# A change to a kernel

A Trainium2 kernel in Tile for eight cores. Each change is traced through the code before it is run; then its result is given, and at the end why.

## The inputs

From the reference program:

~~~python
D_MODEL = 1024
BATCH = 1
SEQ = 256
DEPTH = 2
MLSTM_HEADS = 4
MLSTM_QK_DIM = 64
MLSTM_V_DIM = 128
MLSTM_CONV = 4
MLSTM_CHUNK = 64
DSA_HEADS = 8
DSA_HEAD_DIM = 64
DSA_LATENT = 128
IDX_HEADS = 8
IDX_DIM = 32
IDX_TOPK_MAX = 256
QUERY_BLOCK = 128
REL_BUCKETS = 32
REL_MAX_DIST = 128
D_FF = 2816
N_EXPERTS = 8
TOP_K = 2
D_FF_EXPERT = 3584
MOE_BLOCK = 256
N_DENSE = (DEPTH + 1) // 2
N_MOE = DEPTH // 2
DN_ALPHA = (2 * DEPTH) ** 0.25
DN_BETA = (8 * DEPTH) ** -0.25
LN_EPS = 1e-5
A_QK = 2 * MLSTM_HEADS * MLSTM_QK_DIM
A_V = MLSTM_HEADS * MLSTM_V_DIM
A_GATE = 2 * MLSTM_HEADS
B_Q = DSA_HEADS * DSA_HEAD_DIM
I_Q = IDX_HEADS * IDX_DIM
PROJ_SIZES = (A_QK, A_V, A_V, A_GATE, B_Q, DSA_LATENT, I_Q, IDX_DIM, IDX_HEADS, D_MODEL, D_MODEL)
D_IN_PROJ = sum(PROJ_SIZES)
kernel_name = 'hybrid_mlstm_dsa_moe_deepnorm'
_drawn_inputs = setup_float32
def setup_float32(seed: int = 0) -> dict:
    key = jax.random.key(0)
    ks = jax.random.split(key, 24)
    nrm = lambda k, shape, sc: jax.random.normal(k, shape, jnp.float32) * sc
    D = D_MODEL
    gate_bias = jnp.stack([nrm(ks[3], (DEPTH, MLSTM_HEADS), 0.1),
                           3.0 + nrm(ks[4], (DEPTH, MLSTM_HEADS), 0.5)], axis=1)
    return {
        'x': nrm(ks[0], (BATCH, SEQ, D), 1.0),
        'w_in': nrm(ks[1], (DEPTH, D, D_IN_PROJ), D ** -0.5),
        'mlstm_conv_w': nrm(ks[2], (DEPTH, MLSTM_CONV, A_QK), MLSTM_CONV ** -0.5),
        'mlstm_gate_bias': gate_bias,
        'mlstm_norm_g': 1.0 + nrm(ks[5], (DEPTH, A_V), 0.02),
        'dsa_kv_norm_g': 1.0 + nrm(ks[6], (DEPTH, DSA_LATENT), 0.02),
        'dsa_w_uk': nrm(ks[7], (DEPTH, DSA_HEADS, DSA_HEAD_DIM, DSA_LATENT), DSA_HEAD_DIM ** -0.5),
        'dsa_w_uv': nrm(ks[8], (DEPTH, DSA_HEADS, DSA_LATENT, DSA_HEAD_DIM), DSA_LATENT ** -0.5),
        'rel_bias': nrm(ks[9], (REL_BUCKETS, DSA_HEADS), 0.5),
        'w_branch_a': nrm(ks[10], (DEPTH, A_V, D), A_V ** -0.5 * DN_BETA),
        'w_branch_b': nrm(ks[11], (DEPTH, B_Q, D), B_Q ** -0.5 * DN_BETA),
        'w_out': nrm(ks[12], (DEPTH, D, D), D ** -0.5 * DN_BETA),
        'ln_g': 1.0 + nrm(ks[13], (DEPTH, 2, D), 0.02),
        'ln_b': nrm(ks[14], (DEPTH, 2, D), 0.02),
        'dense_w_gate': nrm(ks[15], (N_DENSE, D, D_FF), D ** -0.5),
        'dense_w_up': nrm(ks[16], (N_DENSE, D, D_FF), D ** -0.5),
        'dense_w_down': nrm(ks[17], (N_DENSE, D_FF, D), D_FF ** -0.5 * DN_BETA),
        'router_w': nrm(ks[18], (N_MOE, D, N_EXPERTS), D ** -0.5),
        'expert_w_gate': nrm(ks[19], (N_MOE, N_EXPERTS, D, D_FF_EXPERT), D ** -0.5),
        'expert_w_up': nrm(ks[20], (N_MOE, N_EXPERTS, D, D_FF_EXPERT), D ** -0.5),
        'expert_w_down': nrm(ks[21], (N_MOE, N_EXPERTS, D_FF_EXPERT, D), D_FF_EXPERT ** -0.5 * DN_BETA),
    }
def setup_float32(seed=0):
    import zlib
    import numpy as np
    out = dict(_drawn_inputs(seed))
    spreads = {}
    factors = {'mlstm_norm_g': 8.0, 'dsa_kv_norm_g': 8.0, 'rel_bias': 2.688}
    for name, (base, spread) in spreads.items():
        noise = np.random.default_rng([zlib.crc32(name.encode()), seed]).standard_normal(out[name].shape)
        drawn = base * np.exp(spread * noise) if base else spread * noise
        out[name] = __import__('jax').numpy.asarray(drawn.astype(out[name].dtype))
    for name, factor in factors.items():
        out[name] = (out[name] * factor).astype(out[name].dtype)
    return out
def setup_inputs():
    return {k: jnp.asarray(v).astype(jnp.bfloat16) for k, v in setup_float32(0).items()}
~~~

## The kernel

This version passes the check below. Parts that the changes do not touch are left out, as marked.

~~~python
import math
import numpy as np
import ml_dtypes
from concourse import mybir
import concourse.bass as bass
from concourse.kernels.custom_comms.mesh import tile_mesh_einops_device, tile_mesh_allgather_device, tile_mesh_reducescatter_device, tile_mesh_alltoall_device
F32 = mybir.dt.float32
F32R = mybir.dt.float32r
BF = mybir.dt.bfloat16
U32 = mybir.dt.uint32
ACT = mybir.ActivationFunctionType
ALU = mybir.AluOpType
AX = mybir.AxisListType
C8 = ("core_a", "core_b", "hbm")
G = [list(range(8))]
ALPHA = (2 * 2) ** 0.25
EPS = 1e-5
# ... lines 18 to 20 left out
CAP = 112
# ... lines 22 to 37 left out
def _bucket_onehot():
    d = np.arange(512, dtype=np.int64)
    dist = 255 - d
    dd = np.maximum(dist, 0)
    lr = (np.log(np.maximum(dd, 1).astype(np.float32) / np.float32(16)) / np.float32(math.log(8.0))).astype(np.float32)
    large = np.minimum(16 + (lr * np.float32(16)).astype(np.int32), 31)
    bk = np.where(dd < 16, dd, large)
# ... lines 45 to 51 left out
def kernel(tc, ins, outs):
    nc = tc.nc
    bf = ml_dtypes.bfloat16
    pid = nc.partition_id()
# ... lines 56 to 62 left out
    cb = np.concatenate([ident_np, bmask.reshape(128, 256), flip_np], 1).astype(bf)
# ... lines 64 to 90 left out
    st = contextlib.ExitStack()
    with st:
        cp = st.enter_context(tc.sbuf_pool(name="const", bufs=1))
        lw = st.enter_context(tc.sbuf_pool(name="lw", bufs=1))
        xp = st.enter_context(tc.sbuf_pool(name="xp", bufs=1))
        wk = st.enter_context(tc.sbuf_pool(name="wk", bufs=1))
# ... lines 97 to 100 left out
        def PS(name="ps", dt=F32, tag="ps"):
            return pp.tile([128, 512 if dt == F32 else 1024], dt, name=tag, tag=tag, bufs={"ps": 6, "pt": 2}[tag])
        def W(shape, dt, name, bufs=1):
            return wk.tile(shape, dt, name=name, tag=name, bufs=bufs)
        def gate_on(d_, after):
            if after is not None:
                tc.add_manual_dep(d_.ins, after.ins.name, mybir.DependencyInfo(mybir.DependencyClass.Sync, mybir.DependencyReason.DATA), reason="prefetch pacing")
            return d_
        def order(i_, d_):
            tc.add_manual_dep(i_.ins, d_.ins.name, mybir.DependencyInfo(mybir.DependencyClass.NoSync, mybir.DependencyReason.DATA), reason="order")
        wz = cp.tile([128, 512], BF, name="wz")
        nc.vector.memset(wz[:], 0.0)
        def warm(k, tag="pt"):
            ps = PS(tag=tag)
            for _ in range(k):
                nc.tensor.matmul(ps[:], lhsT=wz[:, 0:128], rhs=wz[:], start=True, stop=True)
        sched = contextlib.ExitStack()
        sched.enter_context(tc.manual_schedule(engines={PE}))
# ... lines 119 to 133 left out
        identb = cbs[:, 0:128]
# ... lines 135 to 140 left out
        identf = cfs[:, 0:128]
        ONES = cfs[:, 128:256]
        UPPER = cfs[:, 256:384]
        AVG = cfs[:, 384:512]
        SUP = cms[:, 0:128]
        IOTA = cms[:, 128:384]
        IOTA8 = cms[0:32, 384:392]
# ... lines 148 to 153 left out
        def load_layer(l, w, part, after=None, first=None, part2=None):
            def dma(**kw):
                return gate_on(nc.sync.dma_start(**kw), after)
            win = ins["w_in"][l].rearrange("(k p) c -> p k c", p=128)
            def ld(nm, shape, src):
                t = lw.tile(shape, BF, name=nm, tag=nm, bufs=1)
                dma(out=t[:], in_=src)
                w[nm] = t
                return t
            if part == 0:
                ld("wi", [128, 8, 296], win[:, :, O_BC + 128:O_BC + 424])
                if first is not None:
                    first()
            elif part == 1:
                tv = lw.tile([128, 8, 258], BF, name="wt", tag="wt")
                w["wt"] = tv
                wif = lw.tile([128, 8, 8], BF, name="wif", tag="wif")
                dma(out=wif[:], in_=win[:, :, O_IF:O_IF + 8])
                dma(out=tv[:, :, 0:128], in_=win[:, :, bass.ds(head * 128 + O_V, 128)])
                dma(out=tv[:, :, 128:256], in_=win[:, :, O_BC:O_BC + 128])
                nc.gpsimd.tensor_copy(tv[:, :, 256:257], wif[:, :, bass.ds(head, 1)])
                nc.gpsimd.tensor_copy(tv[:, :, 257:258], wif[:, :, bass.ds(head + 4, 1)])
            else:
                if part2 != "rest":
                    tq = lw.tile([128, 8, 128], BF, name="wqk", tag="wqk")
                    w["wqk"] = tq
                    dma(out=tq[:, :, 0:64], in_=win[:, :, bass.ds(head * 64, 64)])
                    dma(out=tq[:, :, 64:128], in_=win[:, :, bass.ds(head * 64 + 256, 64)])
                if part2 == "qk":
                    return
                ld("wbq", [128, 8, 64], win[:, :, bass.ds(pid * 64 + O_BQ, 64)])
                ld("wuk", [64, 128], ins["dsa_w_uk"][l, 0])
                ld("wo", [128, 8, 128], win[:, :, bass.ds(head * 128 + O_O, 128)])
                ld("wga", [128, 8, 128], win[:, :, bass.ds(pid * 128 + O_GA, 128)])
                ld("wgb", [128, 8, 128], win[:, :, bass.ds(pid * 128 + O_GB, 128)])
                ld("wuv", [128, 64], ins["dsa_w_uv"][l, 0])
                ld("wba", [128, 4, 128], ins["w_branch_a"][l].rearrange("(h p) c -> p h c", p=128))
                ld("wbb", [64, 8, 128], ins["w_branch_b"][l].rearrange("(h p) c -> p h c", p=64))
        def load_wout(l, t=None, qs=range(4), after=None):
            if t is None:
                t = ring.tile([128, 8, 1024], BF, name="wout", tag="wout")
            src = ins["w_out"][l].rearrange("(k p) d -> p k d", p=128)
# ... lines 196 to 198 left out
        def make_ik4(w):
            ik4 = lw.tile([128, 8, 4, 32], BF, name="ik4", tag="ik4")
            for j in range(4):
                (nc.gpsimd if j % 2 else nc.vector).tensor_copy(ik4[:, :, j, :], w["wi"][:, :, 256:288])
            w["ik4"] = ik4
# ... lines 204 to 212 left out
        load_layer(0, L, 0, first=first_)
        load_layer(0, L, 2, part2="qk")
        load_layer(0, L, 1)
        load_layer(0, L, 2, part2="rest")
        nc.gpsimd.dma_start(out=vec[64:72, :].rearrange("(l j) (s c) -> (l j) s c", l=2, s=2),
                            in_=ins["mlstm_conv_w"].rearrange("l j (s h c) -> (l j) s h c", s=2, h=4)[:, :, bass.ds(head, 1), :].rearrange("a s o c -> a s (o c)"))
# ... lines 219 to 224 left out
        for b in range(2):
            for k4 in range(2):
                ps = PS("ps", BF)
                for k in range(4):
                    kt = k4 * 4 + k
                    nc.tensor.transpose(ps[:, k * 128:(k + 1) * 128], xn[:, b, kt * 128:(kt + 1) * 128], identb)
                dst = xT[:, b * 128:(b + 1) * 128, k4 * 4:(k4 + 1) * 4]
                src = ps[:, 0:512].rearrange("p (k t) -> p t k", k=4)
                if k4 == 0:
                    nc.vector.tensor_copy(dst, src)
                else:
                    nc.scalar.activation(dst, src, ACT.Copy)
        warm(4)
        make_ik4(L)
        gbf = cp.tile([128, 4], F32, name="gbf")
        nc.gpsimd.tensor_copy(gbf[:], gb[:])
        epst = cp.tile([128, 4], F32, name="epst")
        nc.gpsimd.memset(epst[:, 0:2], EPS)
        nc.gpsimd.memset(epst[:, 2:4], -0.5)
        mhalf = cp.tile([128, 32], F32, name="mhalf")
        nc.gpsimd.memset(mhalf[:], -0.5)
        onesb = cp.tile([1, 128], F32, name="ones1")
        nc.gpsimd.memset(onesb[:], 1.0)
# ... lines 248 to 253 stand in the diff
        hank = cp.tile([128, 2, 256], BF, name="hank")
        dgcs = {}
        bvds = []
        def tables():
            psv = PS("ps", BF)
            nc.tensor.transpose(psv[:, 0:76], vec[:], identb[0:76, 0:76])
            nc.scalar.activation(vecT[:, 0:72], psv[:, 0:72], ACT.Copy)
            nc.scalar.activation(vecT[:, 72:74], psv[:, 72:74], ACT.Copy, scale=0.5)
            nc.scalar.activation(vecT[:, 74:76], psv[:, 74:76], ACT.Copy)
# ... lines 263 to 265 left out
            nc.scalar.activation(bvr[:], psb[0:1, :], ACT.Copy)
            bvd = dp.tile([512], BF, name="bvd")
            nc.scalar.dma_start(out=bvd[:], in_=bvr[:])
            bvds.append(bvd)
        def hankel():
            bvd = bvds[0]
            for b in range(2):
                base = bvd[128 - 128 * b:]
                src = bass.AP(tensor=base.tensor, offset=base.offset, ap=[[1, 128], [1, 256]])
                nc.scalar.dma_start(out=hank[:, b, :], in_=src)
        def make_dgc(l, after):
            dgc = lw.tile([128, 4, 128], F32R, name="dgc", tag="dgc")
            for j in range(4):
                c = 64 + l * 4 + j
                gate_on(nc.gpsimd.tensor_scalar(dgc[:, j, :], identf, vecT[:, c:c + 1], None, ALU.mult), after)
# ... lines 281 to 283 left out
        dd = ring.tile([128, 3, 1024], BF, name="dd", tag="s1")
        load_wout(0, wout, range(1))
        rw = cp.tile([128, 8, 8], BF, name="rw")
        def load_gu(a_, nm_, after):
                gate_on(nc.sync.dma_start(out=dgu[:, a_], in_=ins[nm_][0].rearrange("(k p) f -> p k f", p=128)), after)
        def load_down(after):
            for d_ in (
                nc.sync.dma_start(out=dd[:, 0:2, :], in_=ins["dense_w_down"][0, 0:256, :].rearrange("(f p) d -> p f d", p=128)),
                nc.sync.dma_start(out=dd[0:96, 2, :], in_=ins["dense_w_down"][0, 256:352, :]),
            ):
                gate_on(d_, after)
        def rpow(out, in_):
            n = out.shape[1]
            nc.gpsimd.tensor_tensor(out, in_, epst[:, 0:n], ALU.add)
            nc.gpsimd.tensor_tensor(out, out, epst[:, 2:2 + n], ALU.pow)
        def rhs_all(x, kt):
            return x[:, :, kt]
        def lhs_blk(x, kt, b):
            return x[:, b * 128:(b + 1) * 128, kt]
        e_g = ins["expert_w_gate"][0, 0].rearrange("(k p) f -> p k f", p=128)
        e_u = ins["expert_w_up"][0, 0].rearrange("(k p) f -> p k f", p=128)
        e_d = ins["expert_w_down"][0, 0].rearrange("(c f p) d -> p c f d", p=128, f=2)
        SLOTS = ["s2", "s3", "s4", "s5", "s0", "s1", ((lw, "wi", 2368), (lw, "wt", 2064), (wk, "evac1", 2048)), "wout"]
        chunks = []
# ... lines 308 to 313 stand in the diff
                c, q = divmod(n_piece[0], 3)
                if c >= N_CH:
                    return
                n_piece[0] += 1
                if q == 0:
                    chunks.append([])
                tag = SLOTS[c % len(SLOTS)]
                if isinstance(tag, str):
                    if q == 0:
                        big = ring.tile([128, 3, 2048], BF, name="chunk", tag=tag)
                        chunks[c] = [big[:, i, :] for i in range(3)]
                    t = chunks[c][q]
                else:
                    pool, nm, pad = tag[q]
                    t = pool.tile([128, pad], BF, name="piece", tag=nm)[:, 0:2048]
                    chunks[c].append(t)
                if q < 2:
                    d_ = nc.sync.dma_start(out=t.rearrange("p (k f) -> p k f", k=8), in_=(e_g, e_u)[q][:, :, c * 256:(c + 1) * 256])
                else:
                    d_ = nc.sync.dma_start(out=t.rearrange("p (f d) -> p f d", f=2), in_=e_d[:, c])
                gate_on(d_, after)
        def mixer(l, w, X, hp, wout, mid=lambda a: None):
            with tc.manual_schedule(engines={mybir.EngineType.Activation}):
                return mixer_(l, w, X, hp, wout, mid)
        def mixer_(l, w, X, hp, wout, mid):
            xh = X[0]
            nX = len(X)
# ... lines 341 to 350 left out
            with hi_():
                for s in range(nX):
                    f_ = nc.vector.tensor_copy(own[:, s, :, :], X[s][:, bass.ds(pid * 32, 32), :])
# ... lines 354 to 393 left out
                for r in range(8):
                    src = psc[0:32, 0:256] if r == 0 else sc[:]
# ... lines 396 to 409 left out
            uq = W([128, 260], F32R, "uq")
# ... lines 411 to 482 left out
            i_ = nc.gpsimd.tensor_tensor(th[:], th[:], cvx[:], ALU.mult)
# ... lines 484 to 486 left out
            with hi_():
                pst = PS("ps", BF)
# ... lines 489 to 496 left out
            da = W([128, 2, 128], F32, "da")
# ... lines 498 to 511 left out
            with hi_():
                P = W([128, 2, 256], F32, "P")
# ... lines 514 to 517 left out
                for b in range(2):
                    nk = 128 * (b + 1)
                    for kb in range(b + 1):
                        f_ = nc.tensor.matmul(psL[b][:, kb * 128:(kb + 1) * 128], lhsT=selA[:].rearrange("p r q k -> p (r q) k")[:, b * 128:(b + 1) * 128, kb], rhs=identb, start=False, stop=(kb == b))
# ... lines 522 to 568 left out
            nc.gpsimd.tensor_tensor(emt[:], Mn[:, 1:2], Bc[:, bass.ds(half, 1)], ALU.subtract)
            nc.scalar.activation(emt[:], emt[:], ACT.Exp)
            to = W([128, 128], F32, "to")
            nc.scalar.activation(to[:], pso[:, bass.ds(half * 128, 128)], ACT.Tanh, scale=0.5)
            nc.gpsimd.tensor_scalar(to[:], to[:], 1.0, vecT[:, 72 + l:73 + l], ALU.add, ALU.mult)
            with hi_():
                if not hp:
                    warm(2)
# ... lines 577 to 580 left out
                ol = wk.tile([128, 256], RX, name="ol", tag="ol")
                nc.scalar.activation(ol[:], psO[:, 0:256], ACT.Copy)
            sw = wk.tile([128, 2, 128], RX, name="sw", tag="sw")
            with hi_():
                nc.vector.tensor_tensor(sw[:], wT[:], psS[:, 0:256].rearrange("p (k t) -> p k t", k=2), ALU.mult)
            if not hp:
                warm(1)
            psn = PS()
            for kb in range(2):
                nc.tensor.matmul(psn[:, 0:129], lhsT=sw[:, kb, :], rhs=va[:, kb, :], start=(kb == 0), stop=(kb == 1))
            ns = W([128, 4], F32, "ns")
            bs = W([128, 6], F32, "bs")
            mv = W([128, 2], F32, "mv")
            nc.vector.bn_stats(bs[:], psn[:, 0:128])
            nc.vector.tensor_scalar(ns[:, 3:4], psn[:, 128:129], emt[:], None, ALU.max)
            nc.vector.scalar_tensor_tensor(ns[:, 0:1], psn[:, 128:129], -1.0, ns[:, 3:4], ALU.mult, ALU.max)
            nc.vector.bn_aggr(mv[:], bs[:])
# ... lines 598 to 604 stand in the diff
                nc.tensor.matmul(psy[0:64, 0:256], lhsT=wuv[:], rhs=ol[:], start=True, stop=True)
                ybs = wk.tile([64, nS, 256], BF, name="ybs", tag="ybs")
                nc.scalar.activation(ybs[:, 0, :], psy[0:64, 0:256], ACT.Copy)
                if hp:
                    nc.vector.tensor_tensor(ybs[:, 1, :], psy[0:64, 0:256], ybs[:, 0, :], ALU.subtract)
                ybA = wk.tile([64, 8, nS, 256], BF, name="ybA", tag="ybA")
                tile_mesh_allgather_device(tc, ybA[:], ybs[:], "R p s t -> S p R s t", replica_groups=G)
# ... lines 612 to 614 left out
            if not hp:
                gate1 = branch_gate(1, "wgb")
                warm(3)
            psh = PS()
            nc.tensor.transpose(psh[:, 0:128], hn[:], identf)
            if hp:
                gate1 = branch_gate(1, "wgb")
            yas = wk.tile([128, nS, 128], BF, name="yas", tag="yas")
            if hp:
                ya = W([128, 128], F32, "ya")
                nc.vector.tensor_tensor(ya[:], psh[:, 0:128], to[:], ALU.mult)
                nc.scalar.activation(yas[:, 0, :], ya[:], ACT.Copy)
                nc.vector.tensor_tensor(yas[:, 1, :], ya[:], yas[:, 0, :], ALU.subtract)
            else:
                nc.vector.tensor_tensor(yas[:, 0, :], psh[:, 0:128], to[:], ALU.mult)
            yaA = wk.tile([128, 8, nS, 128], BF, name="yaA", tag="yaA")
            tile_mesh_allgather_device(tc, yaA[:], yas[:], "R p s t -> S p R s t", replica_groups=G, stream="ya")
# ... lines 632 to 637 left out
            for h in range(8):
                for s in range(nS):
                    f_ = nc.tensor.matmul(psBb[:, 0:256], lhsT=w["wbb"][:, h, :], rhs=ybA[:, h, s, :], start=(h == 0 and s == 0), stop=(h == 7 and s == nS - 1))
                    if h == 0 and s == 0:
                        mid("merge", f_)
            nc.vector.scalar_tensor_tensor(mb[:], tg[:, 1, :], 1.0, psBb[:, 0:256], ALU.add, ALU.mult)
            psA = PS()
            for h in range(4):
                for s in range(nS):
                    nc.tensor.matmul(psA[:, 0:256], lhsT=w["wba"][:, h, :], rhs=yaA[:, 2 * h:2 * h + 2, s, :], start=(h == 0 and s == 0), stop=(h == 3 and s == nS - 1))
            nc.vector.scalar_tensor_tensor(ma[:], tg[:, 0, :], 1.0, psA[:, 0:256], ALU.add, ALU.mult)
            mg = wk.tile([128, 8, nS, 32], BF, name="mg", tag="mg")
            mav, mbv = (t[:].rearrange("p (r t) -> p r t", r=8) for t in (ma, mb))
            if hp:
                nc.vector.tensor_tensor(ma[:], ma[:], mb[:], ALU.add)
                nc.scalar.activation(mg[:, :, 0, :], mav, ACT.Copy)
                nc.vector.tensor_tensor(mg[:, :, 1, :], mav, mg[:, :, 0, :], ALU.subtract)
            else:
                nc.vector.tensor_tensor(mg[:, :, 0, :], mav, mbv, ALU.add)
            mgO = wk.tile([128, 8, nS, 32], BF, name="mgO", tag="mgO")
            tile_mesh_alltoall_device(tc, mgO[:].rearrange("p r s t -> p r (s t)"), mg[:].rearrange("p r s t -> p r (s t)"), replica_groups=G)
            warm(6)
            psZ = PS()
            m = nS * 32
            for cb in range(8):
                for kt in range(8):
# ... lines 664 to 693 stand in the diff
            psd = PS()
# ... lines 695 to 711 stand in the diff
        def gather_x(xo, dst):
            xs = W([128, 2, 256], BF, "xs")
            xf = xo[:].rearrange("p t k -> p (t k)")
            nc.scalar.activation(xs[:, 0], xf, ACT.Copy)
            nc.vector.tensor_tensor(xs[:, 1], xf, xs[:, 0], ALU.subtract)
            for s in range(2):
                tile_mesh_allgather_device(tc, dst[s][:].rearrange("p (R t) k -> p R (t k)", R=8), xs[:, s], "R p f -> S p R f", replica_groups=G, stream="x%d" % s)
            return dst
        glu_n = [0]
        def glu_tmp():
            k = glu_n[0] % 2
            glu_n[0] += 1
            tags = (("ma", "ql", "z"), ("mb", "ckT", "zj"))[k]
            return [wk.tile([128, 256], F32, name=nm, tag=t) for nm, t in zip(("th2", "s1", "hf"), tags)]
        def glu(psg, psu, hT, np_, N, lo):
            th, s1, h = glu_tmp()
            nc.scalar.activation(th[0:np_, 0:N], psg, ACT.Tanh, scale=0.5)
            nc.vector.scalar_tensor_tensor(s1[0:np_, 0:N], th[0:np_, 0:N], 1.0, psg, ALU.add, ALU.mult)
            nc.vector.scalar_tensor_tensor(h[0:np_, 0:N], s1[0:np_, 0:N], 0.5, psu, ALU.mult, ALU.mult)
            nc.scalar.activation(hT, h[0:np_, 0:N], ACT.Copy)
            nc.vector.tensor_tensor(lo, h[0:np_, 0:N], hT, ALU.subtract)
        L1 = {}
        wout1 = []
        def mid0(where, f_):
            if where == "sel":
                load_wout(0, wout, range(1, 4), f_)
# ... lines 738 to 745 stand in the diff
                load_small(f_)
                load_pieces(6, f_)
            elif where == "sel":
                load_pieces(2, f_)
            elif where == "merge":
                load_pieces(1, f_)
# ... lines 752 to 758 stand in the diff
        for f in range(3):
            n = fs[f]
            psg = PS()
            psu = PS()
            for (pt, wt) in ((psg, 0), (psu, 1)):
                for s in range(2):
                    for kt in range(8):
                        i = s * 8 + kt
# ... lines 767 to 814 stand in the diff
        xN = wk.tile([128, 2, 1024], BF, name="xN", tag="ybA")
        with tc.high_priority():
            lg = W([32, 8], F32, "lg")
            nc.vector.tensor_copy(lg[:], psR[0:32, 0:8])
            mm = W([32, 8], F32, "mm")
            nc.vector.max(mm[:], lg[:])
            ix = W([32, 8], U32, "ix")
            nc.vector.max_index(ix[:], mm[:], lg[:])
# ... lines 823 to 861 stand in the diff
        def gather_tokens(s0, n, nm):
            xg = wk.tile([128, 8, n], BF, name="xg" + nm, tag="xg" + nm)
            per = 512 // n if n <= 128 else 2
            for k0 in range(0, 8, per):
                kn = min(per, 8 - k0)
                psx = PS()
                for k in range(kn):
                    for j in range(2):
                        nc.tensor.matmul(psx[:, k * n:(k + 1) * n], lhsT=xN[:, j, (k0 + k) * 128:(k0 + k + 1) * 128], rhs=Pm[:, j, s0:s0 + n], start=(j == 0), stop=(j == 1))
                nc.vector.tensor_copy(xg[:, k0:k0 + kn, :], psx[:, 0:kn * n].rearrange("p (k n) -> p k n", n=n))
            return xg
        hTa = [wk.tile([128, 2, 128], BF, name="hTa%d" % i, tag="hTa%d" % i) for i in range(2)]
        for t_ in hTa:
            nc.gpsimd.memset(t_[:, :, CAP:128], 0.0)
        def gate_up(ch, xg, n, hT):
            fn = 2 if 4 * n <= 512 else 1
            for f0 in range(0, 2, fn):
                psg = PS()
                for a in range(2):
                    for fi in range(fn):
                        for kt in range(8):
                            o = kt * 256 + (f0 + fi) * 128
                            nc.tensor.matmul(psg[:, (a * fn + fi) * n:(a * fn + fi + 1) * n], lhsT=ch[a][:, o:o + 128], rhs=xg[:, kt, :], start=(kt == 0), stop=(kt == 7))
# ... lines 885 to 887 left out
                nc.scalar.activation(th[:, 0:m], psg[:, 0:m], ACT.Tanh, scale=0.5)
                nc.vector.scalar_tensor_tensor(s1[:, 0:m], th[:, 0:m], 1.0, psg[:, 0:m], ALU.add, ALU.mult)
                nc.vector.scalar_tensor_tensor(hv, s1[:, 0:m].rearrange("p (f n) -> p f n", n=n), 0.5, psg[:, m:2 * m].rearrange("p (f n) -> p f n", n=n), ALU.mult, ALU.mult)
        def down(ch, hT, psY, first, last, ms):
            for fi in range(2):
                for mi, (m0, mn) in enumerate(ms):
                    for cc in range(2):
                        nc.tensor.matmul(psY[mi][cc][0:mn, :], lhsT=hT[:, fi, m0:m0 + mn], rhs=ch[2][:, fi * 1024 + cc * 512:fi * 1024 + (cc + 1) * 512], start=(first and fi == 0), stop=(last and fi == 1))
        xg = gather_tokens(0, CAP, "a")
        gl = W([128, 2, 2], BF, "gl")
        nc.vector.tensor_copy(gl[:, :, 0], gate[:])
        nc.vector.tensor_tensor(gl[:, :, 1], gate[:], gl[:, :, 0], ALU.subtract)
        def slots(s0, n):
            psg = PS()
            for j in range(2):
                nc.tensor.matmul(psg[0:n, 0:2], lhsT=Pm[:, j, s0:s0 + n], rhs=gl[:, j, :], start=(j == 0), stop=(j == 1))
            g_ = W([128, 2], F32, "g_")
            nc.vector.tensor_copy(g_[0:n, :], psg[0:n, 0:2])
            gs = W([128, 1], F32, "gs")
            nc.vector.tensor_tensor(gs[0:n, :], g_[0:n, 0:1], g_[0:n, 1:2], ALU.add)
            psp2 = PS("ps", BF)
            for j in range(2):
                nc.tensor.transpose(psp2[0:n, j * 128:(j + 1) * 128], Pm[:, j, s0:s0 + n], identb)
            PmT = W([128, 256], BF, "PmT")
            nc.scalar.activation(PmT[0:n, :], psp2[0:n, 0:256], ACT.Copy)
            return gs, PmT
        gs, PmT = slots(0, CAP)
        psY = [[PS(tag="pt"), PS(tag="pt")]]
        for c in range(N_CH + 1):
            if c < N_CH:
                load_pieces(3 * (c + 1) - n_piece[0])
# ... lines 919 to 936 stand in the diff
                    elif c == 0:
                        nc.scalar.activation(dst, src, ACT.Copy)
                    else:
                        nc.vector.tensor_copy(dst, src)
        scatter(ysb, PmT, CAP, False)
        sched.close()
        with tc.If(cntv > CAP):
            n2 = 256 - CAP
            xg2 = gather_tokens(CAP, n2, "b")
            ms = [(0, 128), (128, n2 - 128)]
            psY2 = [[PS(), PS()], [PS(), PS()]]
            for c in range(N_CH):
                t = ring.tile([128, 3, 2048], BF, name="chunk", tag=("s2", "s3", "s4", "s5", "s0", "s1")[c % 6])
                t = [t[:, i, :] for i in range(3)]
                for q in range(2):
                    nc.sync.dma_start(out=t[q].rearrange("p (k f) -> p k f", k=8), in_=(e_g, e_u)[q][:, :, c * 256:(c + 1) * 256])
                nc.sync.dma_start(out=t[2].rearrange("p (f d) -> p f d", f=2), in_=e_d[:, c])
                hT = W([128, 2, n2], BF, "hTb")
                gate_up(t, xg2, n2, hT)
                down(t, hT, psY2, c == 0, c == N_CH - 1, ms)
# ... lines 957 to 972 stand in the diff
~~~

## The check

Each version is built for the chip and then run in the instruction-level simulator with its race detector on. The run must end, and the outputs must be finite and agree with the reference within bounds. A version can fail by a data race, a semaphore race, a deadlock, NaN or inf, wrong values, a read of memory that it has not written, or a refusal by the build. The simulator fills memory that was never written with NaN and refuses most reads of bytes that still belong to an earlier tile. Tile gives a tile its slot at its first write; tiles of one tag take their slots in the order in which the code first writes them, while other ready work may be reordered; a deadlock over slots is found when the kernel is built.

## Change 1, to the kernel above

~~~diff
--- before.py
+++ after.py
@@ -248,6 +248,11 @@
         avgn = cp.tile([128, 2], F32, name="avgn")
         nc.gpsimd.memset(avgn[:, 0:1], -1.0 / 1024.0)
         nc.gpsimd.memset(avgn[:, 1:2], 1.0 / 1024.0)
+        epsc = cp.tile([1, 1], F32, name="epsc")
+        nc.gpsimd.memset(epsc[:], EPS / (ALPHA * ALPHA))
+        onesB = cp.tile([128, 128], BF, name="onesB")
+        nc.gpsimd.memset(onesB[:], 1.0)
+        supB = cp.tile([128, 128], BF, name="supB")
         vecT = cp.tile([128, 76], F32, name="vecT")
         LNG = vecT[:, 0:32].rearrange("p (l a k) -> p l a k", l=2, a=2)
         LNB = vecT[:, 32:64].rearrange("p (l a k) -> p l a k", l=2, a=2)
@@ -308,6 +313,7 @@
         def load_small(after):
             gate_on(nc.sync.dma_start(out=rw[:], in_=ins["router_w"][0].rearrange("(k p) e -> p k e", p=128)), after)
             gate_on(nc.sync.dma_start(out=cms[:], in_=t_cm[:, :]), after)
+            nc.gpsimd.tensor_copy(supB[:], SUP)
         n_piece = [0]
         def load_pieces(k, after=None):
             for _ in range(k):
@@ -598,7 +604,7 @@
             nc.vector.scalar_tensor_tensor(ns[:, 1:2], ns[:, 0:1], EPS, ns[:, 0:1], ALU.mult, ALU.mult)
             nc.vector.tensor_tensor(ns[:, 1:2], ns[:, 1:2], mv[:, 1:2], ALU.add)
             nc.gpsimd.tensor_tensor(ns[:, 2:3], ns[:, 1:2], mhalf[:, 0:1], ALU.pow)
-            hn = W([128, 128], F32, "hn")
+            hn = wk.tile([128, 128], F32, name="hn", tag="da")
             nc.vector.tensor_scalar(hn[:], psn[:, 0:128], mv[:, 0:1], ns[:, 2:3], ALU.subtract, ALU.mult)
             with hi_():
                 psy = PS()
@@ -664,30 +670,42 @@
                     f_ = nc.tensor.matmul(psZ[:, cb * m:(cb + 1) * m], lhsT=(wout[0] if l else wout)[:, kt, cb * 128:(cb + 1) * 128], rhs=mgO[:, kt, :, :], start=(kt == 0), stop=(kt == 7))
             mid("wout", f_)
             return psZ[:, 0:8 * m].rearrange("p (c s t) -> p s t c", c=8, t=32), own
+        def whole(t):
+            return t[:]
+        def toks(h):
+            return lambda t: t[:, 16 * h:16 * h + 16, :]
+        def cols(h):
+            return lambda t: t[:, :, 4 * h:4 * h + 4]
         def layer_norm(parts, xr, coef, l, a, nm, final=False, post=None, stat=None):
             z = W([128, 32, 8], F32, "z")
-            st_ = W([128, 2, 32], F32, "st")
+            st_ = W([128, 32], F32, "st")
+            zj = W([128, 32, 8], F32, "zj")
             cur = xr
-            for p_ in parts:
-                f_ = nc.vector.scalar_tensor_tensor(z[:], p_, coef / ALPHA, cur, ALU.mult, ALU.add)
-                cur = z[:]
+            for p_, piece in parts:
+                f_ = nc.vector.scalar_tensor_tensor(piece(z), p_, coef / ALPHA, piece(cur), ALU.mult, ALU.add)
+                if piece is whole:
+                    cur = z
+                else:
+                    nc.scalar.activation(piece(zj), piece(z), ACT.Square)
             if stat is not None:
                 stat(f_)
-            zj = W([128, 32, 8], F32, "zj")
-            nc.scalar.activation(zj[:], z[:], ACT.Square)
-            nc.vector.tensor_reduce(st_[:, 0, :], z[:], axis=AX.X, op=ALU.add)
+            if parts[0][1] is whole:
+                nc.scalar.activation(zj[:], z[:], ACT.Square)
+            nc.vector.tensor_reduce(st_[:], z[:], axis=AX.X, op=ALU.add)
             psa = PS()
-            warm(6)
-            nc.tensor.matmul(psa[0:32, 64:66], lhsT=st_[:, 0, :], rhs=avgn[:], start=True, stop=True)
+            psm = PS()
+            warm(3)
+            nc.tensor.matmul(psa[0:32, 2:3], lhsT=onesb[0:1, 0:32], rhs=epsc[:], start=True, stop=False)
             for c in range(8):
-                nc.tensor.matmul(psa[0:32, 66:67], lhsT=zj[:, :, c], rhs=avgn[:, 1:2], start=(c == 0), stop=(c == 7))
-            nc.tensor.matmul(psa[:, 0:32], lhsT=AVG, rhs=st_[:, 0, :], start=True, stop=True)
-            warm(6)
+                nc.tensor.matmul(psa[0:32, 0:2], lhsT=z[:, :, c], rhs=avgn[:], start=(c == 0), stop=(c == 7))
+            for c in range(8):
+                nc.tensor.matmul(psa[0:32, 2:3], lhsT=zj[:, :, c], rhs=avgn[:, 1:2], start=False, stop=(c == 7))
+            nc.tensor.matmul(psm[:, 0:32], lhsT=AVG, rhs=st_[:], start=True, stop=True)
+            warm(5)
             sa = W([32, 2], F32, "sa")
             with tc.high_priority():
-                nc.vector.tensor_copy(sa[:, 0:1], psa[0:32, 64:65])
-                nc.vector.tensor_tensor(sa[:, 1:2], sa[:, 0:1], psa[0:32, 65:66], ALU.mult)
-                nc.vector.scalar_tensor_tensor(sa[:, 1:2], psa[0:32, 66:67], EPS / (ALPHA * ALPHA), sa[:, 1:2], ALU.add, ALU.add)
+                nc.vector.tensor_copy(sa[:, 0:1], psa[0:32, 0:1])
+                nc.vector.scalar_tensor_tensor(sa[:, 1:2], psa[0:32, 1:2], sa[:, 0:1], psa[0:32, 2:3], ALU.mult, ALU.add)
                 nc.gpsimd.tensor_tensor(sa[:, 1:2], sa[:, 1:2], mhalf[0:32, 0:1], ALU.pow)
                 dg = W([32, 32], F32, "dg")
                 nc.vector.tensor_scalar(dg[:], identf[0:32, 0:32], sa[:, 1:2], None, ALU.mult)
@@ -695,17 +713,22 @@
             nc.tensor.matmul(psd[:, 0:32], lhsT=ONES[0:32, :], rhs=dg[:], start=True, stop=True)
             if post is not None:
                 post()
-            def bt(t):
-                return t.unsqueeze(2).broadcast_to([128, 32, 8])
+            def bt(t, n=8):
+                return t.unsqueeze(2).broadcast_to([128, 32, n])
             def bk(t):
-                return t.unsqueeze(1).broadcast_to([128, 32, 8])
-            nc.vector.tensor_tensor(z[:], z[:], bt(psa[:, 0:32]), ALU.subtract)
+                return t.unsqueeze(1).broadcast_to([128, 32, t.shape[1]])
+            nc.vector.tensor_tensor(z[:], z[:], bt(psm[:, 0:32]), ALU.subtract)
             nc.vector.tensor_tensor(z[:], z[:], bk(LNG[:, l, a, :]), ALU.mult)
+            if final:
+                o = []
+                for h in range(2):
+                    hs = slice(4 * h, 4 * h + 4)
+                    t = W([128, 32, 4], BF, "of%d" % h)
+                    nc.vector.tensor_tensor(z[:, :, hs], z[:, :, hs], bt(psd[:, 0:32], 4), ALU.mult)
+                    nc.vector.tensor_tensor(t[:], z[:, :, hs], bk(LNB[:, l, a, hs]), ALU.add)
+                    o.append(t)
+                return o
             nc.vector.tensor_tensor(z[:], z[:], bt(psd[:, 0:32]), ALU.mult)
-            if final:
-                o = W([128, 32, 8], BF, "ofin")
-                nc.vector.tensor_tensor(o[:], z[:], bk(LNB[:, l, a, :]), ALU.add)
-                return o
             xo = xp.tile([128, 32, 8], F32, name=nm, tag={"x1": "xa", "x2": "xb", "x3": "xa"}[nm])
             nc.vector.tensor_tensor(xo[:], z[:], bk(LNB[:, l, a, :]), ALU.add)
             return xo
@@ -738,8 +761,6 @@
             elif where == "wout":
                 load_gu(0, "dense_w_gate", f_)
                 load_gu(1, "dense_w_up", f_)
-                load_layer(1, L1, 0, f_)
-                make_ik4(L1)
         def mid1(where, f_):
             if where == "own":
                 load_wout(1, wout1[0], range(2, 4), f_)
@@ -752,7 +773,7 @@
             elif where == "wout":
                 load_pieces(4, f_)
         pm, own0 = mixer(0, L, [xT], True, wout, mid0)
-        x1 = layer_norm([pm[:, 0], pm[:, 1]], own0[:, 0], 0.5, 0, 0, "x1", post=lambda: warm(14))
+        x1 = layer_norm([(pm[:, 0], whole), (pm[:, 1], whole)], own0[:, 0], 0.5, 0, 0, "x1", post=lambda: warm(12))
         X1 = gather_x(x1, XTs)
         hTs = wk.tile([128, 2, 3, 256], BF, name="hTs", tag="yaA")
         fs = [128, 128, 96]
@@ -767,48 +788,44 @@
                         f_ = nc.tensor.matmul(pt[0:n, 0:256], lhsT=dgu[:, wt, kt, f * 128:f * 128 + n], rhs=rhs_all(X1[s], kt), start=(i == 0), stop=(i == 15))
                         if not wout1:
                             load_down(f_)
+                            load_layer(1, L1, 0, f_)
+                            make_ik4(L1)
                             load_layer(1, L1, 1, f_)
                             load_layer(1, L1, 2, f_)
                             wout1.append(load_wout(1, qs=range(2), after=f_))
             glu(psg[0:n, 0:256], psu[0:n, 0:256], hTs[0:n, 0, f, :], n, 256, hTs[0:n, 1, f, :])
-        red = W([128, 2, 16, 8], F32, "redf")
-        for hf in range(2):
-            ev = wk.tile([128, 8, 16, 8], F32, name="ev", tag="evac%d" % hf)
-            for c4 in range(2):
-                psW = PS()
-                for c in range(4):
-                    i = 0
-                    for f in range(3):
-                        for s in range(2):
-                            rt = hTs[0:fs[f], s, f, :].rearrange("p (S h t) -> p S h t", h=2, t=16)[:, :, hf, :]
-                            nc.tensor.matmul(psW[:, c * 128:(c + 1) * 128], lhsT=dd[0:fs[f], f, (c4 * 4 + c) * 128:(c4 * 4 + c + 1) * 128], rhs=rt, start=(i == 0), stop=(i == 5))
-                            i += 1
-                dst = ev[:, :, :, c4 * 4:(c4 + 1) * 4].rearrange("p S t c -> p (S t) c")
-                src = psW[:].rearrange("p (c m) -> p m c", c=4)
-                if c4 == 0:
-                    nc.scalar.activation(dst, src, ACT.Copy)
-                else:
-                    nc.vector.tensor_copy(dst, src)
-            tile_mesh_einops_device(
-                tc, red[:, hf].rearrange("p t c -> p (t c)"), ev[:].rearrange("p S t c -> p S (t c)"),
-                reduce="R p S n -> S p n", op=ALU.add, replica_groups=G, stream="rs%d" % hf)
-        warm(28)
-        x2 = layer_norm([red[:].rearrange("p h t c -> p (h t) c")], x1[:], 1.0, 0, 1, "x2", post=lambda: warm(14), stat=lambda f_: load_pieces(3, f_))
+        red = [W([128, 16, 8], F32, "redf%d" % h) for h in range(2)]
+        with tc.manual_schedule(engines={mybir.EngineType.Pool}):
+            for hf in range(2):
+                ev = wk.tile([128, 8, 16, 8], F32, name="ev", tag="evac%d" % hf)
+                psW = [PS(), PS()]
+                def dense_down(c4, ff):
+                    for c in range(4):
+                        for f in ff:
+                            for s in range(2):
+                                rt = hTs[0:fs[f], s, f, :].rearrange("p (S h t) -> p S h t", h=2, t=16)[:, :, hf, :]
+                                nc.tensor.matmul(psW[c4][:, c * 128:(c + 1) * 128], lhsT=dd[0:fs[f], f, (c4 * 4 + c) * 128:(c4 * 4 + c + 1) * 128], rhs=rt, start=(f == 0 and s == 0), stop=(f == 2 and s == 1))
+                if hf == 0:
+                    for c4 in range(2):
+                        dense_down(c4, (0, 1))
+                for c4 in range(2):
+                    dense_down(c4, (2,) if hf == 0 else (0, 1, 2))
+                    dst = ev[:, :, :, c4 * 4:(c4 + 1) * 4].rearrange("p S t c -> p (S t) c")
+                    src = psW[c4][:].rearrange("p (c m) -> p m c", c=4)
+                    if c4 == 0:
+                        nc.scalar.activation(dst, src, ACT.Copy)
+                    else:
+                        nc.vector.tensor_copy(dst, src)
+                tile_mesh_einops_device(
+                    tc, red[hf][:].rearrange("p t c -> p (t c)"), ev[:].rearrange("p S t c -> p S (t c)"),
+                    reduce="R p S n -> S p n", op=ALU.add, replica_groups=G, stream="rs%d" % hf)
+        warm(18)
+        x2 = layer_norm([(red[h][:], toks(h)) for h in range(2)], x1, 1.0, 0, 1, "x2", post=lambda: warm(12), stat=lambda f_: load_pieces(3, f_))
         X2 = gather_x(x2, XTs)
         pm, _ = mixer(1, L1, X2, False, wout1, mid1)
-        x3 = layer_norm([pm[:, 0]], x2[:], 0.5, 1, 0, "x3", post=lambda: warm(4))
+        x3 = layer_norm([(pm[:, 0], whole)], x2, 0.5, 1, 0, "x3", post=lambda: warm(4))
         x3b = W([128, 32, 8], BF, "x3b")
         nc.scalar.activation(x3b[:], x3[:], ACT.Copy)
-        def to_natural(xb, nm, after=(None, None)):
-            ps = PS("ps", BF)
-            for kt in range(8):
-                nc.tensor.transpose(ps[0:32, kt * 128:(kt + 1) * 128], xb[:, :, kt], identb)
-            t = W([32, 1024], BF, "nat")
-            for i_, d_ in ((nc.scalar.activation(t[:, 0:512], ps[0:32, 0:512], ACT.Copy), after[0]),
-                           (nc.vector.tensor_copy(t[:, 512:1024], ps[0:32, 512:1024]), after[1])):
-                if d_ is not None:
-                    order(i_, d_)
-            return t
         psR = PS()
         for kt in range(8):
             nc.tensor.matmul(psR[0:32, 0:8], lhsT=x3b[:, :, kt], rhs=rw[:, kt, :], start=(kt == 0), stop=(kt == 7))
@@ -823,39 +840,50 @@
             ixf = W([32, 2], F32, "ixf")
             nc.vector.tensor_copy(ixf[:], ix[:, 0:2])
             dl = W([32, 2], F32, "dl")
-            nc.vector.tensor_tensor(dl[:, 0:1], mm[:, 1:2], mm[:, 0:1], ALU.subtract)
-            fx_ = nc.scalar.activation(dl[:, 1:2], dl[:, 0:1], ACT.Exp)
-            nc.vector.tensor_scalar(dl[:, 0:1], dl[:, 1:2], 1.0, None, ALU.add)
-            nc.vector.reciprocal(dl[:, 0:1], dl[:, 0:1])
-            nc.vector.tensor_tensor(dl[:, 1:2], dl[:, 0:1], dl[:, 1:2], ALU.mult)
+            nc.vector.tensor_tensor(dl[:, 0:1], mm[:, 0:1], mm[:, 1:2], ALU.subtract)
+            nc.scalar.activation(dl[:, 1:2], dl[:, 0:1], ACT.Tanh, scale=0.5)
+            o1 = W([32, 8], F32, "o1")
+            o2 = W([32, 8], F32, "o2")
+            nc.vector.tensor_scalar(o1[:], IOTA8, ixf[:, 0:1], 0.5, ALU.is_equal, ALU.mult)
+            nc.vector.tensor_scalar(o2[:], IOTA8, ixf[:, 1:2], 0.5, ALU.is_equal, ALU.mult)
+            g2 = W([32, 8], F32, "g2")
+            nc.vector.tensor_tensor(g2[:], o1[:], o2[:], ALU.subtract)
+            nc.vector.tensor_tensor(o1[:], o1[:], o2[:], ALU.add)
             ga = W([32, 8], F32, "ga")
-            g2 = W([32, 8], F32, "g2")
-            nc.vector.tensor_scalar(g2[:], IOTA8, ixf[:, 1:2], dl[:, 1:2], ALU.is_equal, ALU.mult)
-            nc.vector.tensor_scalar(ga[:], IOTA8, ixf[:, 0:1], dl[:, 0:1], ALU.is_equal, ALU.mult)
-            fg_ = nc.vector.tensor_tensor(ga[:], ga[:], g2[:], ALU.add)
+            nc.vector.scalar_tensor_tensor(ga[:], g2[:], dl[:, 1:2], o1[:], ALU.mult, ALU.add)
         gA = W([128, 2, 8], F32, "gA")
         tile_mesh_allgather_device(
             tc, gA[:].rearrange("p j e -> p (j e)"), ga[:], "R (i j) e -> S (R i) (j e)",
             sizes={"i": 16, "j": 2}, replica_groups=G, stream="x1")
-        x3n = to_natural(x3b, "x3n", (fx_, fg_))
+        pst = PS("ps", BF)
+        for kt in range(8):
+            nc.tensor.transpose(pst[0:32, kt * 128:(kt + 1) * 128], x3b[:, :, kt], identb)
+        x3n = W([32, 1024], BF, "nat")
+        for h in range(2):
+            nc.scalar.activation(x3n[:, h * 512:(h + 1) * 512], pst[0:32, h * 512:(h + 1) * 512], ACT.Copy)
         tile_mesh_allgather_device(
             tc, xN[:].rearrange("p j d -> p (j d)"), x3n[:], "R (i j) d -> S (R i) (j d)",
             sizes={"i": 16, "j": 2}, replica_groups=G, stream="x0")
         warm(9)
+        msk = W([128, 2], F32, "msk")
+        mskb = W([128, 2], BF, "mskb")
         gate = W([128, 2], F32, "gate")
-        f_ = nc.vector.tensor_copy(gate[:], gA[:, :, bass.ds(pid, 1)])
+        with tc.high_priority():
+            f_ = nc.vector.tensor_scalar(mskb[:], gA[:, :, bass.ds(pid, 1)].rearrange("p j o -> p (j o)"), 0.0, None, ALU.is_gt)
+            nc.vector.tensor_copy(msk[:], mskb[:])
         load_pieces(24 - n_piece[0], f_)
-        msk = W([128, 2], F32, "msk")
-        nc.vector.tensor_scalar(msk[:], gate[:], 0.0, None, ALU.is_gt)
+        nc.gpsimd.tensor_copy(gate[:], gA[:, :, bass.ds(pid, 1)].rearrange("p j o -> p (j o)"))
         psp = PS()
-        nc.tensor.matmul(psp[:, 0:2], lhsT=SUP, rhs=msk[:], start=True, stop=False)
-        nc.tensor.matmul(psp[:, 1:2], lhsT=ONES, rhs=msk[:, 0:1], start=False, stop=True)
-        nc.tensor.matmul(psp[:, 2:4], lhsT=ONES, rhs=msk[:], start=True, stop=True)
+        nc.tensor.matmul(psp[:, 0:2], lhsT=supB[:], rhs=mskb[:], start=True, stop=False)
+        nc.tensor.matmul(psp[:, 1:2], lhsT=onesB[:], rhs=mskb[:, 0:1], start=False, stop=True)
+        nc.tensor.matmul(psp[:, 2:4], lhsT=onesB[:], rhs=mskb[:], start=True, stop=True)
+        warm(4)
         pos = W([128, 4], F32, "pos")
-        nc.vector.tensor_copy(pos[:], psp[:, 0:4])
         Pm = W([128, 2, 256], BF, "Pm")
-        for j in range(2):
-            nc.vector.tensor_scalar(Pm[:, j, :], IOTA, pos[:, j:j + 1], msk[:, j:j + 1], ALU.is_equal, ALU.mult)
+        with tc.high_priority():
+            nc.vector.tensor_copy(pos[:], psp[:, 0:4])
+            for j in range(2):
+                nc.vector.tensor_scalar(Pm[:, j, :], IOTA, pos[:, j:j + 1], msk[:, j:j + 1], ALU.is_equal, ALU.mult)
         cnt = W([1, 1], mybir.dt.int32, "cnt")
         nc.vector.tensor_tensor(cnt[:], pos[0:1, 2:3], pos[0:1, 3:4], ALU.add)
         cntv = nc.values_load(cnt[0:1, 0:1], min_val=0, max_val=256)
@@ -919,18 +947,20 @@
                 gate_up(chunks[c], xg, CAP, hTa[c % 2])
             if c:
                 down(chunks[c - 1], hTa[(c - 1) % 2], psY, c == 1, c == N_CH, [(0, 128)])
-        ysb = wk.tile([128, 1024], BF, name="ysb", tag="yaA")
-        nc.scalar.activation(ysb[0:CAP, 0:512], psY[0][0][0:CAP, :], ACT.Copy, scale=gs[0:CAP, :])
-        nc.vector.tensor_scalar(ysb[0:CAP, 512:1024], psY[0][1][0:CAP, :], gs[0:CAP, :], None, ALU.mult)
-        ev = wk.tile([128, 8, 16, 2, 8], BF, name="ev", tag="evac0")
+        ysb = [wk.tile([128, 512], BF, name="ysb%d" % c, tag=("yaA", "ybA")[c]) for c in range(2)]
+        for h in range(2):
+            hs = slice(256 * h, 256 * h + 256)
+            nc.scalar.activation(ysb[0][0:CAP, hs], psY[0][0][0:CAP, hs], ACT.Copy, scale=gs[0:CAP, :])
+            nc.vector.tensor_scalar(ysb[1][0:CAP, hs], psY[0][1][0:CAP, hs], gs[0:CAP, :], None, ALU.mult)
+        evs = [wk.tile([128, 8, 16, 2, 4], BF, name="ev%d" % h, tag="evac%d" % h) for h in range(2)]
         def scatter(ysb, PmT, n, add):
             for c2 in range(4):
                 psZ = PS()
                 for c in range(2):
                     cb = c2 * 2 + c
-                    nc.tensor.matmul(psZ[:, c * 256:(c + 1) * 256], lhsT=ysb[0:n, cb * 128:(cb + 1) * 128], rhs=PmT[0:n, :], start=True, stop=True)
+                    nc.tensor.matmul(psZ[:, c * 256:(c + 1) * 256], lhsT=ysb[cb // 4][0:n, (cb % 4) * 128:(cb % 4 + 1) * 128], rhs=PmT[0:n, :], start=True, stop=True)
                 for c in range(2):
-                    dst = ev[:, :, :, :, c2 * 2 + c].rearrange("p R i j -> p R j i")
+                    dst = evs[c2 // 2][:, :, :, :, c2 % 2 * 2 + c].rearrange("p R i j -> p R j i")
                     src = psZ[:, c * 256:(c + 1) * 256].rearrange("p (j R i) -> p R j i", j=2, R=8)
                     if add:
                         nc.vector.tensor_tensor(dst, src, dst, ALU.add)
@@ -957,16 +987,26 @@
             for mi, (m0, mn) in enumerate(ms):
                 gs2, PmT2 = slots(CAP + m0, mn)
                 for c in range(2):
-                    nc.vector.tensor_scalar(ysb[0:mn, c * 512:(c + 1) * 512], psY2[mi][c][0:mn, :], gs2[0:mn, :], None, ALU.mult)
+                    nc.vector.tensor_scalar(ysb[c][0:mn, :], psY2[mi][c][0:mn, :], gs2[0:mn, :], None, ALU.mult)
                 scatter(ysb, PmT2, mn, True)
-        redb = W([128, 32, 8], BF, "redb")
-        tile_mesh_reducescatter_device(
-            tc, redb[:].rearrange("p t c -> p (t c)"), ev[:].rearrange("p S i j c -> p S (i j c)"),
-            "R p S n -> S p n", replica_groups=G)
-        of = layer_norm([redb[:]], x3[:], 1.0, 1, 1, "xo", final=True)
-        on = to_natural(of, "on")
-        oA = wk.tile([128, 2, 1024], BF, name="oA", tag="yaA")
-        tile_mesh_allgather_device(
-            tc, oA[:].rearrange("p j d -> p (j d)"), on[:], "R (i j) d -> S (R i) (j d)",
-            sizes={"i": 16, "j": 2}, replica_groups=G)
-        nc.sync.dma_start(out=outs[0][0].rearrange("(p j) d -> p j d", j=2), in_=oA[:])
+        redb = [W([128, 32, 4], BF, "redb%d" % h) for h in range(2)]
+        with tc.manual_schedule(engines={mybir.EngineType.Pool}):
+            for h in range(2):
+                tile_mesh_einops_device(
+                    tc, redb[h][:].rearrange("p t c -> p (t c)"), evs[h][:].rearrange("p S i j c -> p S (i j c)"),
+                    reduce="R p S n -> S p n", op=ALU.add, replica_groups=G, stream="rs%d" % h)
+        of = layer_norm([(redb[h][:], cols(h)) for h in range(2)], x3, 1.0, 1, 1, "xo", final=True)
+        for h in range(2):
+            pst = PS("ps", BF)
+            for kt in range(4):
+                nc.tensor.transpose(pst[0:32, kt * 128:(kt + 1) * 128], of[h][:, :, kt], identb)
+            on = wk.tile([32, 512], BF, name="on%d" % h, tag=("nat", "P")[h])
+            if h == 0:
+                nc.scalar.activation(on[:], pst[0:32, 0:512], ACT.Copy)
+            else:
+                nc.vector.tensor_copy(on[:], pst[0:32, 0:512])
+            oA = wk.tile([128, 2, 512], BF, name="oA%d" % h, tag=("yaA", "ybA")[h])
+            tile_mesh_allgather_device(
+                tc, oA[:].rearrange("p j d -> p (j d)"), on[:], "R (i j) d -> S (R i) (j d)",
+                sizes={"i": 16, "j": 2}, replica_groups=G, stream="x%d" % h)
+            nc.sync.dma_start(out=outs[0][0].rearrange("(p j) d -> p j d", j=2)[:, :, h * 512:(h + 1) * 512], in_=oA[:])
~~~

### Trace

1. The hunks in order.
 - Constants: adds `epsc` [1,1], `onesB` and `supB` [128,128] BF in pool `cp`.
 - `load_small`: adds a Pool copy of `SUP` into `supB`.
 - Mixer: `hn` moves to tag `da`.
 - `layer_norm`: parts become (tensor, piece) pairs; `st_` is [128,32]; PSUM tiles `psa` and `psm`; new accumulation groups at columns 0:2 and 2:3 of `psa`; the final output is split into `of0`/`of1`.
 - `mid0`: `load_layer(1, L1, 0)` and `make_ik4` move into the dense loop.
 - Dense down: `redf` is split, two `psW` banks, `dense_down(c4, ff)`, Pool under manual schedule.
 - Router: Tanh gate, `o1`/`o2`, `pst`, tag `nat`, masks in BF, `supB`/`onesB` matmuls.
 - Tail: `ysb` is split over tags `yaA` and `ybA`; `evs` over `evac0` and `evac1`; `redb` is split; `on` on tags `nat` and `P`; `oA` on `yaA` and `ybA`.

2. Constants. `epsc`, `onesB` are memset by Pool where they are made. `supB` is written by `nc.gpsimd.tensor_copy(supB[:], SUP)`, after the `cms` DMA in the same function; `SUP` is `cms[:, 0:128]`. Its reader is the `psp` matmul, after mixer 1 in which `load_small(f_)` sits. Both operands are SBUF, legal for Pool. Closed by program order with Tile's tracking of writes and reads. The growth is about 516 bytes per partition, too small for a sum.

3. `hn` on tag `da`. `da` is [128,2,128] F32, 1024 bytes; `hn` needs 512. Does a reader of `da` come after the write of `hn`? The lines that read `da` are left out, so no finding rests here. `hn` is read by `nc.tensor.transpose(psh[:, 0:128], hn[:], identf)`, under its own name.

4. `layer_norm` groups in `psa`. The order on PE is: eps matmul into column 2 with `start=True, stop=False`; `z` matmuls into 0:2 with `start=(c == 0)`; `zj` matmuls into 2:3 with `start=False`. Does column 2 keep eps? The Trainium skill's page on PSUM says that a first matmul clears the written bits of the whole 2 KiB bank on the quadrants it writes. Both groups write partitions 0-31 of one bank. At `z`, c = 0, the bit of column 2 goes clear, so `zj` c = 0 overwrites 5e-6 in place of adding to it. c = 1 to 7 add. The loss is eps alone: 1e-5 / 2 beside a variance near 1, a few parts per million. It is a real fault of arithmetic, too small for the bounds.

5. The rest of `layer_norm`. `avgn` is [-1/1024, 1/1024], so column 0 is minus the mean and column 1 the mean. `sa` = -mean² + E[z²], the variance. Each `scalar_tensor_tensor` there takes `psa[0:32, 1:2]` and `psa[0:32, 2:3]`: two tensor inputs in PSUM for one VectorE instruction. The Trainium skill's page on PSUM says that VectorE may take at most one tensor input from PSUM and that the second reads as zeros. The scalar `sa[:, 0:1]` is SBUF, but in0 and in1 are both PSUM. On the chip E[z²] would be lost and the base of the pow would be -mean², negative. Whether the build or simulator enforces that is not shown. The older code had `tensor_tensor(sa[:, 1:2], sa[:, 0:1], psa[0:32, 65:66])` and a second instruction with one PSUM input each, so it does not vouch for the new form. This stays open as a hazard.

6. Pieces. With `toks(h)`, h = 0 covers tokens 0-15 and h = 1 16-31; `cols(h)` covers k 0-3 and 4-7. Together they fill `z` and `zj`. With `whole`, two parts chain through `cur = z`. Shapes agree: `redf` [128,16,8], `redb` [128,32,4]. Closed.

7. `mid0` move. `load_layer(1, L1, 0, f_)` now runs once, guarded by `if not wout1`, before parts 1 and 2 and the append to `wout1`. `make_ik4` reads `L1["wi"]`, set the line before. Mixer 1 comes later. Closed.

8. Dense down, hf = 0. `dense_down(0, (0, 1))`: for c = 0, f = 0, s = 0 starts at columns 0:128 and three matmuls add. c = 1 starts at 128:256 in the same bank (512 fp32 are 2 KiB), all four quadrants, and clears the bits of c = 0. c = 2 and c = 3 do the same. Afterwards only c = 3's bits are set. `dense_down(0, (2,))` has `start=(f == 0 and s == 0)`, false. For c = 0, f = 2, s = 0 the bits are clear: it overwrites the sum of f = 0 and 1. s = 1 adds. So blocks 0, 1 and 2 of each bank lose f = 0, 1, which is 256 of 352 rows of the down projection, and c = 3 alone is right. The same holds for c4 = 1. For hf = 1 each c runs f = 0, 1, 2 whole before the next start, so it is right. Finite wrong values in `x2` for the first half of each core's tokens: a certain fault of values, if the run gets there.

9. Router. Tanh(d/2)·0.5 + 0.5 gives the larger gate; `o1`,`o2` carry 0.5, `g2` their difference. ga = g2·tanh + (o1+o2): 0.5(1±t). Right. The mask is 0 or 1, exact in BF; `psp` groups: 0:2 starts, 1:2 adds while its bits are set, 2:4 starts last. Closed.

10. `evs` tags. `evac1` also holds piece 2 of chunk 6 (`(wk, "evac1", 2048)`). Its last reader is `down(chunks[6], ...)` in trip c = 7; N_CH is 3584/256 = 14, so this precedes the scatter. The later If block uses `ring` tags only. Closed.

11. `ysb[1]` on tag `ybA`. `wk` has `bufs=1` and the tiles `ybA`, `xN`, `ysb[1]`, `oA1` pass no other count, so the tag is one slot. `xN` is `wk.tile([128, 2, 1024], BF, name="xN", tag="ybA")`. When is `xN` read last? `gather_tokens` has `lhsT=xN[:, j, ...]` and is called twice: `xg = gather_tokens(0, CAP, "a")` before the loop, and `xg2 = gather_tokens(CAP, n2, "b")` inside `with tc.If(cntv > CAP)`. The second is traced whatever `cntv` holds, so it counts as an accessor.

12. First write of `ysb[1]`: `nc.vector.tensor_scalar(ysb[1][0:CAP, hs], ...)`, before the If. It needs the slot, hence the release of `xN`, which depends on every accessor of `xN`, the If's matmuls included. The If follows: `scatter(ysb, PmT, CAP, False)` makes PE matmuls that read `ysb[1]` (cb = 4 to 7), and the If is traced after them. The If also writes `ysb[c]` and adds onto `evs`, which the first scatter writes. So the If cannot go before the first write of `ysb[1]`.

13. The ring is: `ysb[1]` write waits for the release of `xN`; the release waits for the `xg2` matmuls in the If; the If waits for the scatter that reads `ysb[1]`. Could the slot be given earlier? A second slot would do it, but `bufs=1`. In the code before, the one `ysb` was in `yaA`, where `hTs` had no read in the If. `ysb[0]` in `yaA` is likewise free; `ybA` is not. No reordering breaks the ring.

14. Remaining tail. `oA1` on `ybA` and `oA0` on `yaA` come after the If and the scatters, so they alone would close; `on1` on `P` (2048 bytes) needs 1024, and `P`'s readers are in the mixers. Nothing more.

15. Ranking. The slot ring over `ybA` is certain on every schedule and is met when the kernel is built, before any value exists. Behind it stand the overwritten partial sums of step 8 and the two PSUM inputs of step 5. The last could be refused by the build if the builder checks it, but the printed lines do not show such a check. The forecast is a deadlock over slots.

Verdict before the run: it deadlocks (chance of passing: 3 in 100).

### Result

The version deadlocked.

~~~text
concourse.bass_interp.DeadlockException: Deadlock detected!
Tile ysb1_2553 (needed by I-2555, InstTensorScalarPtr from kernel.py::954) is waiting for a slot of tag 'ybA' of pool 'wk' (bufs=1); all of that tag's slots are held by xN_1780.
If the tiles on a line above must be live at the same time, raise bufs= for their tag or give some of them another tag.
~~~

## Trying a fix

Steps 11 to 13 found it: ysb1_2553, needed by I-2555, waits for tag 'ybA' (bufs=1), held by xN_1780, which the If reads. Tag 'P' has no printed reader there. The patch also mends steps 4, 5 and 8: cleared written bits and two PSUM inputs.

~~~diff
--- before.py
+++ after.py
@@ -696,7 +696,7 @@
             psm = PS()
             warm(3)
-            nc.tensor.matmul(psa[0:32, 2:3], lhsT=onesb[0:1, 0:32], rhs=epsc[:], start=True, stop=False)
             for c in range(8):
                 nc.tensor.matmul(psa[0:32, 0:2], lhsT=z[:, :, c], rhs=avgn[:], start=(c == 0), stop=(c == 7))
+            nc.tensor.matmul(psa[0:32, 2:3], lhsT=onesb[0:1, 0:32], rhs=epsc[:], start=True, stop=False)
             for c in range(8):
                 nc.tensor.matmul(psa[0:32, 2:3], lhsT=zj[:, :, c], rhs=avgn[:, 1:2], start=False, stop=(c == 7))
@@ -705,6 +705,6 @@
             sa = W([32, 2], F32, "sa")
             with tc.high_priority():
-                nc.vector.tensor_copy(sa[:, 0:1], psa[0:32, 0:1])
-                nc.vector.scalar_tensor_tensor(sa[:, 1:2], psa[0:32, 1:2], sa[:, 0:1], psa[0:32, 2:3], ALU.mult, ALU.add)
+                nc.vector.tensor_copy(sa[:], psa[0:32, 0:2])
+                nc.vector.scalar_tensor_tensor(sa[:, 1:2], sa[:, 1:2], sa[:, 0:1], psa[0:32, 2:3], ALU.mult, ALU.add)
                 nc.gpsimd.tensor_tensor(sa[:, 1:2], sa[:, 1:2], mhalf[0:32, 0:1], ALU.pow)
                 dg = W([32, 32], F32, "dg")
@@ -801,9 +801,11 @@
                 psW = [PS(), PS()]
                 def dense_down(c4, ff):
+                    if 0 in ff:
+                        nc.tensor.matmul(psW[c4][:], lhsT=wz[:, 0:128], rhs=wz[:], start=True, stop=False)
                     for c in range(4):
                         for f in ff:
                             for s in range(2):
                                 rt = hTs[0:fs[f], s, f, :].rearrange("p (S h t) -> p S h t", h=2, t=16)[:, :, hf, :]
-                                nc.tensor.matmul(psW[c4][:, c * 128:(c + 1) * 128], lhsT=dd[0:fs[f], f, (c4 * 4 + c) * 128:(c4 * 4 + c + 1) * 128], rhs=rt, start=(f == 0 and s == 0), stop=(f == 2 and s == 1))
+                                nc.tensor.matmul(psW[c4][:, c * 128:(c + 1) * 128], lhsT=dd[0:fs[f], f, (c4 * 4 + c) * 128:(c4 * 4 + c + 1) * 128], rhs=rt, start=False, stop=(f == 2 and s == 1))
                 if hf == 0:
                     for c4 in range(2):
@@ -948,5 +950,5 @@
             if c:
                 down(chunks[c - 1], hTa[(c - 1) % 2], psY, c == 1, c == N_CH, [(0, 128)])
-        ysb = [wk.tile([128, 512], BF, name="ysb%d" % c, tag=("yaA", "ybA")[c]) for c in range(2)]
+        ysb = [wk.tile([128, 512], BF, name="ysb%d" % c, tag=("yaA", "P")[c]) for c in range(2)]
         for h in range(2):
             hs = slice(256 * h, 256 * h + 256)
~~~

`ysb1` needs 1024 bytes and takes the 2048-byte slot of `P`, so its first write no longer waits for the If; `on1` takes that slot after the If. One zero matmul opens each `psW` bank and every later product adds. `psa` keeps eps, and the variance line has one PSUM input. Tile sizes do not grow. The risk is a race or refusal in the renamed collective streams of the tail, which no run has reached. Chance of passing: 72 in 100.

The patched version stopped with an error in the simulator.

~~~text
concourse.bass_interp.WorkerFailure: Worker process crashed during simulation: 1 (exit code 1), 2 (exit code 1), 3 (exit code 1), 4 (exit code 1), 5 (exit code 1), 6 (exit code 1), 7 (exit code 1), 8 (exit code 1)
Worker 1 raised RuntimeError: I-1023: start=False matmul into ps_985 outside an open accumulation group in that PSUM bank (none started, already stopped, or the data belongs to another group): missing start=True?
(The other workers' errors are in this exception's `raised`, and on stderr.)
~~~

### A second try, on top of the first

The slot deadlock is gone: the build ended. The first patch fell short at step 8. The message names I-1023 and ps_985. If ids run on by one, `psW` is 985 and 986, the zero matmul 987, the 16 products 988 to 1003, the second bank 1004 to 1020. Then `dense_down(0, (2,))` issues 1021 and 1022 for c = 0, the latter with `stop=(f == 2 and s == 1)` true, and 1023 is c = 1, s = 0 with `start=False`. The first stop thus closed the group that one zero matmul had opened for the whole bank, "already stopped" in the message's words. One opening needs one stop, on the bank's last product, c = 3. Both `hf` passes use this line, and c = 3 is last in each.

~~~diff
--- before.py
+++ after.py
@@ -807,5 +807,5 @@
                             for s in range(2):
                                 rt = hTs[0:fs[f], s, f, :].rearrange("p (S h t) -> p S h t", h=2, t=16)[:, :, hf, :]
-                                nc.tensor.matmul(psW[c4][:, c * 128:(c + 1) * 128], lhsT=dd[0:fs[f], f, (c4 * 4 + c) * 128:(c4 * 4 + c + 1) * 128], rhs=rt, start=False, stop=(f == 2 and s == 1))
+                                nc.tensor.matmul(psW[c4][:, c * 128:(c + 1) * 128], lhsT=dd[0:fs[f], f, (c4 * 4 + c) * 128:(c4 * 4 + c + 1) * 128], rhs=rt, start=False, stop=(c == 3 and f == 2 and s == 1))
                 if hf == 0:
                     for c4 in range(2):
~~~

Each bank now has one start, the zero matmul over all 512 columns, and one stop, the product c = 3, f = 2, s = 1, after which the copy reads it. The 24 products per bank all fall between. `psp` already ends a wider group with a stop on one of its columns in the same manner. The first layer norm has run with its new groups. Unseen so far are mixer 1, the router and the tail's collectives, where a race may still show. Chance of passing: 77 in 100.

The patched version passed the check.

The run confirms the slot change and one start and one stop per `psW` bank; the patched version was not run on a chip. The patch cures the fault. The changes to eps and to the two PSUM inputs passed with the rest, so no run tested them alone. The choice of `P` rests in part on left-out lines, since the mixers' reads of it are not all printed; the passing run shows that its slot is free in time. The patch adds two zero matmuls per `hf` pass, and `on1` now follows the readers of `ysb[1]` on one slot. One tile for both halves on `yaA` would also do.

## Why change 1 failed

A slot comes free only after the last access traced for its tile, and an access inside `tc.If` counts whatever the condition turns out to be. That a slot is taken at first write comes from the statement of the check. Before the change the single `ysb` and `oA` lay on `yaA`, and no printed tile after `xN` was on `ybA`, so nothing asked for the slot of `xN`.

The second fault has its own rule, shown by the second run: in this kernel the simulator takes a `start=False` matmul only while a group is open in that PSUM bank, and a stop on some columns closes it for all. Four blocks opened by one matmul therefore need one stop, on the last product. This part is the checker's. On the chip, by the Trainium skill's page on PSUM, the last-matmul flag has no observable effect, while a start clears the written bits of the whole bank in the quadrants it writes. The zero matmul therefore cures step 8 there, and moving the stop serves the check.

On a chip. The build stops while the instructions are being ordered, so no program exists and nothing reaches a chip.

The trace in hindsight. Steps 11 to 13 decided it.

The last sentence of step 10 holds for the expert chunks alone: the If also takes `wk` tiles, such as `hTb` and `PmT`. Step 13 looks at `hTs` on `yaA`, but the last tile there before `ysb` is mixer 1's `yaA`, which is not read in the If either.

Step 3 rested on left-out lines, as it said. The patched version leaves `hn` on `da` and passes, so that doubt closes for the check.

Steps 4 and 8 foresaw lost sums with finite values. The refusal in the second run shows that the simulator also checks for an open group, so both forms would likely have been refused before any value was compared. No run tried them as the change wrote them. In the patched version the `z` group ends before the eps matmul starts its own, and a zero matmul opens each `psW` bank, with later products adding. For step 5, both columns are copied to `sa` first, so the combining instruction has one PSUM input. Whether the build refuses two remains open.

To carry over. When a new tile is put on a one-slot tag, find the last access, read or write, of the tile that holds it, those inside a later `tc.If` included, and check that this access does not itself have to follow the new tile's first write. When blocks in the same quadrants of a PSUM bank are summed in turns, let only the first matmul into the bank start and, for the check, only the last one stop.
